# A change to a kernel

A Trainium2 kernel in Tile for eight cores. Each change is traced through the code before it is run; then its result is given, and at the end why.

## The inputs

From the reference program:

~~~python
D_MODEL = 2048
BATCH = 1
SEQ = 256
DEPTH = 1
PLE_DIM = 256
D_MIX = D_MODEL
MLSTM_HEADS = 4
MLSTM_HEAD_DIM = (D_MIX // 2) // MLSTM_HEADS
MLSTM_WIDTH = MLSTM_HEADS * MLSTM_HEAD_DIM
MLSTM_CHUNK = 64
FOX_HEADS = 8
FOX_HEAD_DIM = (D_MIX - MLSTM_WIDTH) // FOX_HEADS
FOX_WIDTH = FOX_HEADS * FOX_HEAD_DIM
FOX_BLOCK = 128
D_FF = ((8 * D_MODEL // 3 + 255) // 256) * 256
CONV_WIDTH = 3
EPS = 1e-6
IN_SIZES = (MLSTM_WIDTH, MLSTM_WIDTH, MLSTM_WIDTH, MLSTM_WIDTH, MLSTM_HEADS, MLSTM_HEADS,
            FOX_WIDTH, FOX_WIDTH, FOX_WIDTH, FOX_HEADS)
IN_TOTAL = sum(IN_SIZES)
kernel_name = "hymba_style_mlstm_fox_convffn_ple"
_drawn_inputs = setup_float32
def setup_float32(seed: int = 0) -> dict:
    key = jax.random.key(0)
    ks = jax.random.split(key, 20)
    nrm = jax.random.normal
    f32 = jnp.float32
    x = nrm(ks[0], (BATCH, SEQ, D_MODEL), f32)
    p = nrm(ks[1], (DEPTH, BATCH, SEQ, PLE_DIM), f32)
    mix_norm_g = 1.0 + 0.02 * nrm(ks[2], (DEPTH, D_MODEL), f32)
    w_in = nrm(ks[3], (DEPTH, D_MODEL, IN_TOTAL), f32) * D_MODEL ** -0.5
    m_i_bias = 0.1 * nrm(ks[4], (DEPTH, MLSTM_HEADS), f32)
    m_f_bias = jnp.linspace(3.0, 6.0, MLSTM_HEADS, dtype=f32)[None, :] + 0.01 * nrm(ks[5], (DEPTH, MLSTM_HEADS), f32)
    mlstm_gate_bias = jnp.concatenate([m_i_bias, m_f_bias], axis=-1)
    mlstm_out_g = 1.0 + 0.02 * nrm(ks[6], (DEPTH, MLSTM_WIDTH), f32)
    fox_q_g = 1.0 + 0.02 * nrm(ks[7], (DEPTH, FOX_HEAD_DIM), f32)
    fox_k_g = 1.0 + 0.02 * nrm(ks[8], (DEPTH, FOX_HEAD_DIM), f32)
    fox_f_bias = jnp.linspace(1.0, 5.0, FOX_HEADS, dtype=f32)[None, :] + 0.01 * nrm(ks[9], (DEPTH, FOX_HEADS), f32)
    w_out = nrm(ks[10], (DEPTH, D_MIX, D_MODEL), f32) * D_MIX ** -0.5
    ffn_norm_g = 1.0 + 0.02 * nrm(ks[11], (DEPTH, D_MODEL), f32)
    w_up = nrm(ks[12], (DEPTH, D_MODEL, 2 * D_FF), f32) * D_MODEL ** -0.5
    conv_w = nrm(ks[13], (DEPTH, CONV_WIDTH, D_FF), f32) * CONV_WIDTH ** -0.5
    conv_b = 0.02 * nrm(ks[14], (DEPTH, D_FF), f32)
    w_down = nrm(ks[15], (DEPTH, D_FF, D_MODEL), f32) * D_FF ** -0.5
    ple_norm_g = 1.0 + 0.02 * nrm(ks[16], (DEPTH, D_MODEL), f32)
    w_ple_gate = nrm(ks[17], (DEPTH, D_MODEL, D_MODEL), f32) * D_MODEL ** -0.5
    w_ple_proj = nrm(ks[18], (DEPTH, PLE_DIM, D_MODEL), f32) * PLE_DIM ** -0.5
    return {"x": x, "p": p, "mix_norm_g": mix_norm_g, "w_in": w_in,
            "mlstm_gate_bias": mlstm_gate_bias, "mlstm_out_g": mlstm_out_g,
            "fox_q_g": fox_q_g, "fox_k_g": fox_k_g, "fox_f_bias": fox_f_bias,
            "w_out": w_out, "ffn_norm_g": ffn_norm_g, "w_up": w_up, "conv_w": conv_w,
            "conv_b": conv_b, "w_down": w_down, "ple_norm_g": ple_norm_g,
            "w_ple_gate": w_ple_gate, "w_ple_proj": w_ple_proj}
def setup_float32(seed=0):
    import zlib
    import numpy as np
    out = dict(_drawn_inputs(seed))
    spreads = {}
    factors = {'mlstm_out_g': 7.57,
     'fox_q_g': 8.0,
     'fox_k_g': 8.0,
     'ffn_norm_g': 4.192,
     'conv_b': 5.95,
     'ple_norm_g': 8.0}
    for name, (base, spread) in spreads.items():
        noise = np.random.default_rng([zlib.crc32(name.encode()), seed]).standard_normal(out[name].shape)
        drawn = base * np.exp(spread * noise) if base else spread * noise
        out[name] = __import__('jax').numpy.asarray(drawn.astype(out[name].dtype))
    for name, factor in factors.items():
        out[name] = (out[name] * factor).astype(out[name].dtype)
    return out
def setup_inputs():
    return {k: jnp.asarray(v).astype(jnp.bfloat16) for k, v in setup_float32(0).items()}
~~~

## The kernel

This version passes the check below. Parts that the changes do not touch are left out, as marked.

~~~python
import numpy as np
import concourse.bass as bass
from concourse import mybir
from concourse.libnrt import PhysicalAddress, get_dma_mask_from_physical, logical_to_physical_core_id
BF = mybir.dt.bfloat16
F32 = mybir.dt.float32
ACT = mybir.ActivationFunctionType
OP = mybir.AluOpType
AX = mybir.AxisListType
ALL8 = ("core_a", "core_b", "hbm")
EPS = 1e-6
BIG = 1e30
FF = 704
def input_shard_spec():
    return {
        "w_in": (None, "hbm", None),
        "mix_norm_g": (None, "hbm"),
        "mlstm_out_g": (None, ALL8),
        "w_out": (None, None, ALL8),
        "ffn_norm_g": (None, ALL8),
        "conv_w": (None, None, ALL8),
        "conv_b": (None, ALL8),
# ... lines 23 to 27 left out
def kernel(tc, ins, outs):
# ... lines 29 to 31 left out
    V, S, P, T, Q = nc.vector, nc.scalar, nc.gpsimd, nc.tensor, nc.sync
    ET = mybir.EngineType
    SQ_EPS = float(np.sqrt(EPS))
    CH = ((0, 128), (128, 64), (192, 64))
    tri_np = np.zeros((128, 256), np.float32)
    tri_np[:, 0:128] = np.triu(np.ones((128, 128), np.float32))
    tri_np[:, 128:256] = 1.0
    tri_tab = nc.inline_tensor(tri_np, name="tri_tab")
# ... lines 40 to 50 left out
    ):
# ... lines 52 to 57 left out
        }
        def pack(o, sizes):
            for name, n in sizes:
                offs_of[name] = o
                o += (n + 31) // 32 * 32
        pack(53248, (("dg", 1024), ("lnb", 1024), ("vbb", 1024), ("fr", 2048), ("fsq", 1024), ("fv_", 2048), ("qn", 512),
                     ("kn", 512), ("av", 1024), ("Fm", 1024), ("Fm0", 512), ("jm", 768), ("dm", 512), ("W", 1536),
                     ("mqk", 2048), ("trif", 1024), ("s_f", 1024), ("s_m", 2056)))
        pack(53248, (("abuf", 6144), ("act", 3072), ("base_0", 1024), ("base_1", 1024), ("base_2", 1024), ("gt_0", 1024),
                     ("gt_1", 1024), ("gt_2", 1024), ("hprj_0", 1024), ("hprj_1", 1024), ("hprj_2", 1024), ("s6_0", 512),
                     ("s6_1", 512), ("s6_2", 512)))
        def st(shape, dtype, name):
            if name in offs_of:
                return ov.tile(shape, dtype, name=name, offset=offs_of[name])
            return sb.tile(shape, dtype, name=name)
        def ps(dtype=F32):
            return pp.tile([128, 512 if dtype == F32 else 1024], dtype, name="ps", tag="ps")
        def table(i):
            S.add_instruction(mybir.InstLoadActFuncSet(name=nc.get_next_instruction_name(), act_func_set_id=i))
# ... lines 77 to 82 left out
        identf = st([128, 128], F32, "identf")
        ident = st([128, 128], BF, "ident")
        onesf = st([128, 128], F32, "onesf")
        ones = st([128, 128], BF, "ones")
        zf = st([128, 128], F32, "zf")
        maskts = st([128, 128], F32, "maskts")
# ... lines 89 to 101 left out
        def load(out, in_, deep=1):
            i = Q.dma_start(out=out, in_=in_)
            if deep == 0:
                return i
            inflight.append((i, 2 * int(np.prod(out.shape))))
            total = 0
            for n, (prev, size) in enumerate(reversed(inflight)):
                if total >= 780000:
                    if len(inflight) > 10:
                        tc.add_manual_dep(i.ins, prev.ins.name, sync, reason="loads in flight")
                    break
                total += size
            return i
        def groups_of(n, g):
            return [(k, min(k + g, n)) for k in range(0, n, g)]
        x = ins["x"]
        xt = st([128, 2, 1024], BF, "xt")
# ... lines 119 to 122 left out
        S.dma_start(out=mixg[:], in_=ins["mix_norm_g"][0].rearrange("(k p) -> p k", p=128))
        S.dma_start(out=trif[:], in_=tri_tab[:, :])
        wi = ins["w_in"][0].rearrange("(k p) c -> p k c", p=128)
        wz = {}
        def load_in(name, base):
            t = st([128, 8, 2, 128], BF, "w_" + name)
            wz[name] = t
            for lo, hi in ((0, 3), (3, 6), (6, 8)):
                load(
                    out=t[:, lo:hi].rearrange("p k h c -> p k (h c)"),
                    in_=wi[:, lo:hi, bass.ds(q_hm * 256 + base, 256)],
                )
        load_in("fq", 4104)
        load_in("fk", 5128)
        wg = st([128, 8, 10], BF, "wg")
# ... lines 138 to 152 left out
        S.dma_start(out=cols[:, 0:1], in_=ins["fox_q_g"][0].rearrange("(p o) -> p o", o=1))
        S.dma_start(out=cols[:, 1:2], in_=ins["fox_k_g"][0].rearrange("(p o) -> p o", o=1))
        S.dma_start(out=cols[:, 2:3], in_=ins["mlstm_out_g"][0].rearrange("(p o) -> p o", o=1))
        S.dma_start(out=cols[:, 4:6], in_=ins["ffn_norm_g"][0].rearrange("(k p) -> p k", p=128))
        S.dma_start(out=cols[:, 6:8], in_=ins["ple_norm_g"][0].rearrange("(k p) -> p k", p=128))
        pt = st([128, 2, 256], BF, "pt")
        wpj = st([128, 2, 256], BF, "wpj")
        load(out=pt[:], in_=ins["p"][0, 0].rearrange("(b t) c -> t b c", t=128))
        load(out=wpj[:], in_=ins["w_ple_proj"][0].rearrange("(k p) c -> p k c", p=128))
        wo = st([128, 16, 256], BF, "wo")
        wor = ins["w_out"][0].rearrange("(k p) c -> p k c", p=128)
        for k, e in groups_of(16, 3):
            load(out=wo[:, k:e], in_=wor[:, k:e])
        xc = st([128, 2, 256], BF, "xc")
        load(out=xc[:], in_=xr[:, :, bass.ds(q_pid * 256, 256)])
        cwr = st([4, 704], BF, "cwr")
        load(out=cwr[0:3, :], in_=ins["conv_w"][0], deep=0)
        load(out=cwr[3:4, :], in_=ins["conv_b"][0:1, :], deep=0)
        wu = st([128, 16, 1408], BF, "wu")
        wur = ins["w_up"][0].rearrange("(k p) c -> p k c", p=128)
        later = []
        def defer(out, in_):
            later.append((out, in_))
        def issue(n, cause):
            for i in range(min(n, len(later))):
                out_, in_ = later.pop(0)
                d = load(out=out_, in_=in_)
                if i == 0 and cause is not None:
                    tc.add_manual_dep(d.ins, cause.ins.name, sync, reason="loads behind an exchange")
        def load_up(dst, src, n, kk):
            for k, e in groups_of(16, kk):
                defer(wu[:, k:e, dst:dst + n], wur[:, k:e, bass.ds(q_pid * FF + src, n)])
        load_up(0, 0, 256, 3)
        load_up(768, 5632, 256, 3)
        load_up(704, 5632 + 640, 64, 8)
        load_up(256, 256, 256, 3)
        load_up(768 + 256, 5632 + 256, 256, 3)
        load_up(512, 512, 192, 4)
        load_up(768 + 512, 5632 + 512, 128, 6)
        wd = st([128, 6, 2048], BF, "wd")
        wdr = ins["w_down"][0, 0:640, :].rearrange("(k p) c -> p k c", p=128)
        for c in range(0, 2048, 512):
            for k, e in ((0, 2), (2, 4), (4, 5)):
                defer(wd[:, k:e, c:c + 512], wdr[:, k:e, c:c + 512])
            defer(wd[0:64, 5, c:c + 512], ins["w_down"][0, 640:704, c:c + 512])
# ... lines 198 to 203 left out
        r_m = st([128, 1028], BF, "r_m")
        r_o = st([128, 256], BF, "r_o")
        r_v = [st([128, 384], BF, f"r_v{b}") for b in range(2)]
        e1 = [[st([128, 8, 128], BF, f"e1{n}_{c}") for n in "mf"] for c in range(2)]
        e2 = [[st([128, 8, 128], BF, f"e2_{c}{j}") for j in range(2)] for c in range(2)]
        e2s = [st([128, 8, 2], BF, f"e2s_{c}") for c in range(2)]
        rd = [st([128, 8, 2 * n], BF, f"rd_{c}") for c, (_, n) in enumerate(CH)]
        e3 = [st([128, 8, 2 * n], BF, f"e3_{c}") for c, (_, n) in enumerate(CH)]
        e3s = [st([128, 8, 2], BF, f"e3s_{c}") for c in range(3)]
        e4 = [st([n, 8, 256], BF, f"e4_{c}") for c, (_, n) in enumerate(CH)]
        shared = [r_f, r_g, r_m, r_o, *r_v, *e1[0], *e1[1], *e2[0], *e2[1], *e2s, *rd, *e3, *e3s, *e4]
        with tc.collective(replica_groups=groups, shared_outs=[t[:] for t in shared], sems=28) as cc:
            n_sem = [0]
            def sem():
                n_sem[0] += 1
                return cc.sems[n_sem[0] - 1]
            def swap_send(dst, src):
                s_ = sem()
                inc = 0
                for arm in tc.SwitchCoreId([ET.Pool], n=128):
                    peer = logical_to_physical_core_id(arm.logical ^ 1)
                    to = PhysicalAddress.from_phys(peer)
                    mask = get_dma_mask_from_physical(arm.pa.phys, peer)
                    inc = bin(mask).count("1")
                    cc.remote_dma(dst, src, remote_sem=s_, pid=to.pnc, routing_id=to.rid, dma_engine_mask=mask)
                cc.wait_inc(s_, inc, acquire=[dst])
            def cast(dst, src, **pat):
                s_ = sem()
                inc = cc.remote_dma_broadcast_einops(dst, src, remote_sem=s_, **(pat or {"repeat": "R p f -> S p R f"}))
                return lambda: cc.wait_inc(s_, inc, acquire=[dst])
            def gather(dst, src):
                cast(dst, src)()
            def keep_warm(n, w=128):
                pw = ps()
                for _ in range(n):
                    T.matmul(pw[:, 0:w], lhsT=ones[:], rhs=warm[:, 0:w], start=True, stop=True)
            with tc.manual_schedule(engines={ET.PE, ET.DVE, ET.Activation}):
# ... lines 241 to 324 left out
                def in_m(i, nm, h):
                    for k in range(8):
                        T.matmul(pm[i][:, h * 256:(h + 1) * 256], lhsT=wz[nm][:, k, h, :], rhs=xT[:, k, :],
                                 start=k == 0, stop=k == 7)
                        if k < 7:
                            T.matmul(pm[i][:, h * 256:h * 256 + 1], lhsT=wz[nm][:, k, h, :], rhs=xlo[:, k:k + 1],
                                     start=False, stop=False)
                        if k == 6:
                            T.matmul(pm[i][:, h * 256:h * 256 + 1], lhsT=wz[nm][:, 7, h, :], rhs=xlo[:, 7:8],
                                     start=False, stop=False)
                def in_m_lo(i):
                    V.tensor_tensor(s_m[:, 1024 + 2 * i:1026 + 2 * i], pm[i][:, 0:512:256],
                                    s_m[:, i * 512:(i + 1) * 512:256], OP.subtract)
# ... lines 338 to 419 left out
                V.tensor_tensor_reduce(jm[:, 128:384], pts[:, 128:384], Fc[:, 1], scale=1.0, scalar=-3e38,
                                       op0=OP.subtract, op1=OP.max, accum_out=mx[:, 1:2])
                dm = st([128, 256], BF, "dm")
                for b in range(2):
                    S.activation(dm[:, b * 128:(b + 1) * 128], identf[:], ACT.Copy, scale=mx[:, b:b + 1])
                av = st([128, 256], F32, "av")
                V.tensor_tensor(av[:], pA[:, 0:256], Fc[:, 0], OP.subtract)
                Mb = st([128, 256], F32, "Mb")
                V.tensor_tensor_scan(Mb[:], av[:], av[:], 0.0, OP.max, OP.max)
                flo = st([128, 256], F32, "flo")
                P.tensor_tensor(flo[:], Fc[:, 0], Mb[:], OP.add)
                po = [ps(), ps()]
                s_o = st([128, 256], BF, "s_o")
                for sl, reg in ((0, t_opar), (1, t_par)):
                    for k in range(8):
                        T.matmul(po[sl][:, 0:256],
                                 lhsT=wz["mo"][:, k, bass.ds(reg, 1), :].rearrange("p o c -> p (o c)"),
                                 rhs=xT[:, k, :], start=k == 0, stop=k == 7)
                S.copy(s_o[:], po[0][:, 0:256])
                swap_send(r_o[:], s_o[:])
                W = st([128, 384], F32, "W")
                V.tensor_tensor(W[:, 0:128], Mb[:, 0:128], maskst[:], OP.subtract)
                V.tensor_tensor(W[:, 256:384], Mb[:, 128:256], maskst[:], OP.subtract)
                S.activation(W[:, 0:128], W[:, 0:128], ACT.Exp, bias=acol[:, 0:1], scale=-1.0)
                S.activation(W[:, 128:256], Mb[:, 128:256], ACT.Exp, bias=acol[:, 0:1], scale=-1.0)
                S.activation(W[:, 256:384], W[:, 256:384], ACT.Exp, bias=acol[:, 1:2], scale=-1.0)
                S.activation(flo[:], flo[:], ACT.Exp, scale=-1.0)
                pv = [ps(), ps()]
                s_v = [st([128, 384], BF, f"s_v{b}") for b in range(2)]
                def in_v(b, between=None, later=None):
                    for k in range(8):
                        T.matmul(pv[b][:, 0:256], lhsT=xT[:, k, b * 128:(b + 1) * 128],
                                 rhs=wz["mv"][:, k].rearrange("p h c -> p (h c)"), start=k == 0, stop=k == 7)
                    if between is not None:
                        between()
                    for sl, reg in ((0, t_opar), (1, t_par)):
                        if sl == 1 and later is not None:
                            later()
                        for k in range(8):
                            T.matmul(pv[b][:, 256 + sl * 128:384 + sl * 128], lhsT=xT[:, k, b * 128:(b + 1) * 128],
                                     rhs=wz["fv"][:, k, bass.ds(reg, 1), :].rearrange("p o c -> p (o c)"),
                                     start=k == 0, stop=k == 7)
                    i = S.activation(s_v[b][:], pv[b][:, 0:384], ACT.Copy, scale=rx[:, b:b + 1])
                    swap_send(r_v[b][:], s_v[b][:])
                    issue((3, 5)[b], i)
                in_v(0)
                in_v(1)
                pst = ps()
                T.matmul(pst[:, 0:256], lhsT=kn[:, 0:128], rhs=qn[:], start=True, stop=False)
                T.matmul(pst[:, 0:128], lhsT=ident[:], rhs=maskstb[:], start=False, stop=False)
                T.matmul(pst[:, 0:256], lhsT=nones[:], rhs=dm[:], start=False, stop=True)
                T.matmul(pst[:, 256:384], lhsT=kn[:, 128:256], rhs=qn[:, 128:256], start=True, stop=False)
                T.matmul(pst[:, 256:384], lhsT=ident[:], rhs=maskstb[:], start=False, stop=False)
                T.matmul(pst[:, 256:384], lhsT=nones[:], rhs=dm[:, 128:256], start=False, stop=True)
                pfT = st([128, 384], BF, "pfT")
                S.activation(pfT[:, 0:256], pst[:, 0:256], ACT.Exp, bias=nF[:, 0:1])
                S.activation(pfT[:, 256:384], pst[:, 256:384], ACT.Exp, bias=nF[:, 1:2])
                mqk = st([128, 4, 256], BF, "mqk")
                for i in range(2):
                    V.tensor_tensor(mqk[:, 2 * i:2 * i + 2].rearrange("p a t -> p (a t)"), pm[i][:],
                                    r_m[:, i * 512:(i + 1) * 512], OP.add)
                z0 = st([128, 4], F32, "z0")
                for i in range(2):
                    V.tensor_tensor(z0[:, 2 * i:2 * i + 2], pm[i][:, 0:512:256], r_m[:, i * 512:(i + 1) * 512:256], OP.add)
                V.tensor_tensor(z0[:], z0[:], r_m[:, 1024:1028], OP.add)
                z0l = st([128, 4], BF, "z0l")
                V.tensor_copy(mqk[:, :, 0], z0[:])
                V.tensor_tensor(z0l[:], z0[:], mqk[:, :, 0], OP.subtract)
                V.scalar_tensor_tensor(W[:, 0:256], W[:, 0:256], rx16[:, 0:1], rxb[:], OP.mult, OP.mult)
                V.scalar_tensor_tensor(W[:, 256:384], W[:, 256:384], rx16[:, 1:2], rxb[:, 128:256], OP.mult, OP.mult)
                osr = st([128, 256], F32, "osr")
                V.tensor_tensor(osr[:], po[1][:, 0:256], r_o[:], OP.add)
                P.tensor_tensor(osr[:], osr[:], rxb[:], OP.mult)
                P.tensor_scalar(osr[:], osr[:], -80.0, None, OP.max)
                S.activation(osr[:], osr[:], ACT.Exp, scale=-1.0)
                S.activation(osr[:], osr[:], ACT.Ln, bias=1.0)
                mv = st([128, 2, 2, 128], BF, "mv")
                fv = st([128, 2, 128], BF, "fv")
                hp = [st([128, 2, 128], BF, f"hp{b}") for b in range(2)]
                hsq = st([128, 2, 256], BF, "hsq")
                vv = st([128, 2, 128], F32, "vv")
                def vals(b):
                    V.scalar_tensor_tensor(mv[:, b].rearrange("p h c -> p (h c)"), pv[b][:, 0:256], rx[:, b:b + 1],
                                           r_v[b][:, 0:256], OP.mult, OP.add)
                    V.scalar_tensor_tensor(fv[:, b], pv[b][:, 384:512], rx[:, b:b + 1],
                                           r_v[b][:, 256:384], OP.mult, OP.add)
                def pv_mm(dst, l0, l1, pT, b):
                    if b == 0:
                        T.matmul(dst, lhsT=l0, rhs=pT[:, 0:128], start=True, stop=True)
                    else:
                        T.matmul(dst, lhsT=l0, rhs=pT[:, 128:256], start=True, stop=False)
                        T.matmul(dst, lhsT=l1, rhs=pT[:, 256:384], start=False, stop=True)
                pd = ps()
                def den(n, pT_):
                    for b in range(2):
                        pv_mm(pd[:, n * 256 + b * 128:n * 256 + b * 128 + 128], ones[:], ones[:], pT_, b)
                nn = st([128, 256], F32, "nn")
                rec = st([128, 256], F32, "rec")
                ph = [ps(), None]
                pq = [None, None]
                def attn_pv(b):
                    ph[b] = ph[b] or ps()
                    pq[b] = ps()
                    for i, reg in enumerate((t_par, t_opar)):
                        pv_mm(ph[b][:, i * 128:(i + 1) * 128],
                              *[mv[:, r, bass.ds(reg, 1), :].rearrange("p o c -> p (o c)") for r in range(2)], pmT, b)
                    pv_mm(pq[b][:, 0:128], fv[:, 0], fv[:, 1], pfT, b)
                def attn_sq(b):
                    S.activation(hsq[:, b], ph[b][:, 0:256], ACT.Square)
                def attn_fox(b):
                    i = V.tensor_tensor(hp[b][:, 1], pq[b][:, 0:128], rec[:, b * 128:b * 128 + 128], OP.mult)
                    w = cast(e1[b][1][:], hp[b][:, 1])
                    if b == 1:
                        issue(2, i)
                    return w
                def attn_sum(b):
                    for i in range(2):
                        T.matmul(pw[:, b * 128:b * 128 + 128], lhsT=ones[:], rhs=hsq[:, b, i * 128:(i + 1) * 128], start=i == 0, stop=i == 1)
                pS = ps()
                T.matmul(pS[:, 0:256], lhsT=mqk[:, 2, 0:128], rhs=mqk[:, 0, :], start=True, stop=False)
                for d in range(2):
                    T.matmul(pS[0:1, 0:1], lhsT=mqk[:, 2 + d, 0:1], rhs=z0l[:, d:d + 1], start=False, stop=False)
                    T.matmul(pS[0:1, 0:1], lhsT=z0l[:, 2 + d:3 + d], rhs=mqk[:, d, 0:1], start=False, stop=False)
                T.matmul(pS[:, 0:256], lhsT=mqk[:, 3, 0:128], rhs=mqk[:, 1, :], start=False, stop=True)
                for d in range(2):
                    T.matmul(pS[:, 256:384], lhsT=mqk[:, 2 + d, 128:256], rhs=mqk[:, d, 128:256], start=d == 0, stop=d == 1)
                pmT = st([128, 384], BF, "pmT")
                V.tensor_tensor(pmT[:], pS[:, 0:384], W[:], OP.mult)
                ptp = ps(BF)
                for k in range(2):
                    for b in range(2):
                        T.transpose(ptp[:, k * 256 + b * 128:k * 256 + b * 128 + 128], pt[:, b, k * 128:(k + 1) * 128], ident[:])
                pT = st([128, 2, 256], BF, "pT")
                S.copy(pT[:].rearrange("p k t -> p (k t)"), ptp[:, 0:512])
                vals(0)
                den(1, pfT)
                den(0, pmT)
                S.activation(rec[:], pd[:, 256:512], ACT.Ln)
                attn_pv(0)
                V.scalar_tensor_tensor(nn[:], pd[:, 0:256], -1.0, flo[:], OP.mult, OP.max)
                S.activation(rec[:], rec[:], ACT.Exp, scale=-1.0)
                vals(1)
                wf0 = attn_fox(0)
                attn_pv(1)
                attn_sq(0)
                attn_sq(1)
                wf1 = attn_fox(1)
                V.tensor_tensor(nn[:], pd[:, 0:256], nn[:], OP.max)
                V.scalar_tensor_tensor(nn[:], nn[:], EPS, nn[:], OP.mult, OP.mult)
                pw = ps()
                attn_sum(0)
                attn_sum(1)
                rows = [slice(b * 128, b * 128 + 128) for b in range(2)]
                for b in range(2):
                    V.scalar_tensor_tensor(vv[:, b], pw[:, rows[b]], 1.0 / 256, nn[:, rows[b]], OP.mult, OP.add)
                    S.activation(vv[:, b], vv[:, b], ACT.Ln)
                for b in range(2):
                    V.scalar_tensor_tensor(vv[:, b], vv[:, b], 0.5, osr[:, rows[b]], OP.mult, OP.add)
                    S.activation(vv[:, b], vv[:, b], ACT.Exp, scale=-1.0)
                wm = []
                for b in range(2):
                    i = V.scalar_tensor_tensor(hp[b][:, 0], ph[b][:, 0:128], outg, vv[:, b], OP.mult, OP.mult)
                    wm.append(cast(e1[b][0][:], hp[b][:, 0]))
                issue(2, i)
                hprj = [st([n, 256], F32, f"hprj_{c}") for c, (_, n) in enumerate(CH)]
                pj_ = [ps(), ps()]
                ppj = [pj_[0][:, 0:256], pj_[0][:, 256:512], pj_[1][:, 0:256]]
                for c, (t0, n) in enumerate(CH):
                    for k in range(2):
                        T.matmul(ppj[c][0:n], lhsT=pT[:, k, t0:t0 + n], rhs=wpj[:, k], start=k == 0, stop=k == 1)
                keep_warm(10, 256)
                x1 = [st([128, 2, 128], F32, f"x1_{b}") for b in range(2)]
                x1g = [st([128, 256], BF, f"x1g_{b}") for b in range(2)]
                x1c = [st([128, 2], BF, f"x1c_{b}") for b in range(2)]
                x1s = [st([128, 2, 128], BF, f"x1s_{b}") for b in range(2)]
                py = [None, None]
                def outproj_fox(b):
                    py[b] = [ps(), ps()]
                    for j in range(2):
                        T.matmul(py[b][j][:, 0:128], lhsT=xc[:, b, j * 128:(j + 1) * 128], rhs=ident[:], start=True, stop=False)
                    for j in range(2):
                        for k in range(8, 16):
                            T.matmul(py[b][j][:, 0:128], lhsT=wo[:, k, j * 128:(j + 1) * 128],
                                     rhs=e1[b][1][:, k - 8], start=False, stop=False)
                def outproj_m(b, j):
                    d = py[b][j][:, 0:128]
                    for k in range(8):
                        T.matmul(d, lhsT=wo[:, k, j * 128:(j + 1) * 128],
                                 rhs=e1[b][0][:, k], start=False, stop=k == 7)
                    i = V.tensor_scalar(x1g[b][:, j * 128:(j + 1) * 128], d, cf[:, 4 + j:5 + j], None, OP.mult)
                    S.activation(x1s[b][:, j], d, ACT.Square)
                    w = cast(e2[b][j][:], x1g[b][:, j * 128:(j + 1) * 128])
                    if b == 1 and j == 1:
                        issue(100, i)
                    return w
                def outproj_keep(b):
                    for j in range(2):
                        S.copy(x1[b][:, j], py[b][j][:, 0:128])
                def outproj_sum(b):
                    pq = ps()
                    for j in range(2):
                        T.matmul(pq[:, 0:1], lhsT=x1s[b][:, j], rhs=ones[:, 0:1], start=j == 0, stop=j == 1)
                    V.tensor_copy(x1c[b][:, 0:1], pq[:, 0:1])
                    V.tensor_tensor(x1c[b][:, 1:2], pq[:, 0:1], x1c[b][:, 0:1], OP.subtract)
                    return cast(e2s[b][:], x1c[b][:])
                abuf = st([128, 6, 256], F32, "abuf")
                act = st([128, 6, 256], BF, "act")
# ... lines 627 to 629 left out
                def ffn_scale_col(b):
                    c = rsum[:, b:b + 1]
                    V.tensor_reduce(c, e2s[b][:], AX.XY, OP.add)
                    V.tensor_scalar(c, c, 1.0 / 2048, EPS, OP.mult, OP.add)
                    P.tensor_tensor(c, c, mh[:], OP.pow)
                    V.tensor_scalar(dr[:, b], identf[:], c, None, OP.mult)
                def ffn_scale_row(b):
                    pr = ps()
                    T.matmul(pr[:, 0:128], lhsT=onesf[:], rhs=dr[:, b], start=True, stop=True)
                    V.tensor_copy(r1b[:, b], pr[:, 0:128])
                def up(j, b, between=None):
                    pu = ps()
                    offs = (j * 128, 768 + j * 128) if j < 5 else (640,)
                    for i, o in enumerate(offs):
                        for k in range(16):
                            r, h = k % 8, k // 8
                            if between is not None and i == 1 and k == 0:
                                between()
                            T.matmul(pu[:, i * 128:(i + 1) * 128], lhsT=wu[:, 2 * r + h, o:o + 128],
                                     rhs=e2[b][h][:, r], start=k == 0, stop=k == 15)
                    return pu
                def glu_a(j, b, pu):
                    n = 128 if j < 5 else 64
                    t0 = b * 128
                    pgate = pu[:, 128:256] if j < 5 else pu[64:128, 0:128]
                    rgate = r1b[:, b] if j < 5 else r1b[64:128, b]
                    gsb = rot.tile([128, 128], BF, name="gsb")
                    yb = rot.tile([128, 128], F32, name="yb")
                    a_ = abuf[0:n, j]
                    V.tensor_tensor(a_[:, t0:t0 + 128], pu[0:n, 0:128], r1b[0:n, b], OP.mult)
                    S.activation(yb[0:n], a_[:, t0:t0 + 128], ACT.Identity, scale=cw[0:n, j, 2:3], bias=cw[0:n, j, 3:4])
                    V.tensor_tensor(gsb[0:n], pgate, rgate, OP.mult)
                    return j, b, n, t0, a_, gsb, yb
                def glu_b(g):
                    j, b, n, t0, a_, gsb, yb = g
                    yg = rot.tile([128, 128], BF, name="yg")
                    for tap, d in ((1, 1), (0, 2)):
                        lo = d if b == 0 else 0
                        V.scalar_tensor_tensor(yb[0:n, lo:128], a_[:, t0 + lo - d:t0 + 128 - d], cw[0:n, j, tap:tap + 1],
                                               yb[0:n, lo:128], OP.mult, OP.add)
                    S.activation(yg[0:n], yb[0:n], ACT.Gelu)
                    return j, n, t0, gsb, yg
                def glu_c(g):
                    j, n, t0, gsb, yg = g
                    V.tensor_tensor(act[0:n, j, t0:t0 + 128], yg[0:n], gsb[0:n], OP.mult)
                wf0()
                outproj_fox(0)
                wf1()
                outproj_fox(1)
                wm[0]()
                cw = st([128, 6, 4], F32, "cw")
                pcw = ps()
                for j in range(6):
                    n = 128 if j < 5 else 64
                    T.matmul(pcw[0:n, j * 4:j * 4 + 4], lhsT=cwr[:, j * 128:j * 128 + n], rhs=ident[0:4, 0:4], start=True, stop=True)
                w0 = [outproj_m(0, 0), outproj_m(0, 1)]
                wm[1]()
                w1 = [outproj_m(1, 0)]
                w0.append(outproj_sum(0))
                w1.append(outproj_m(1, 1))
                outproj_keep(0)
                outproj_keep(1)
                for c, (t0, n) in enumerate(CH):
                    S.activation(hprj[c][:], ppj[c][0:n], ACT.Copy, scale=0.5)
                V.memset(act[64:128, 5, :], 0.0)
                V.tensor_copy(cw[:, 0:5].rearrange("p j f -> p (j f)"), pcw[:, 0:20])
                V.tensor_copy(cw[0:64, 5], pcw[0:64, 20:24])
                for w in w0:
                    w()
                table(10)
                pu0 = up(0, 0, lambda: w1.append(outproj_sum(1)))
                for w in w1:
                    w()
                ffn_scale_col(0)
# ... lines 704 to 714 left out
                pu1 = up(1, 1)
                g1 = glu_a(1, 1, pu1)
                glu_c(h1)
                h0 = glu_b(g0)
                h1 = glu_b(g1)
                glu_c(h0)
                last = h1
                for n, (j, b) in enumerate(((5, 0), (2, 0), (3, 0), (4, 0), (5, 1), (2, 1), (3, 1), (4, 1))):
                    g0 = glu_a(j, b, up(j, b))
                    if last is not None:
                        glu_c(last)
                    last = glu_b(g0)
                    if n == 0:
                        V.memset(wd[64:128, 5, :], 0.0)
                    if n in (3, 7):
                        glu_c(last)
                        last = None
                sd = [st([128, 8, 2 * n], BF, f"sd_{c}") for c, (_, n) in enumerate(CH)]
                x2 = [st([128, 2, n], F32, f"x2_{c}") for c, (_, n) in enumerate(CH)]
                def down(c, lo, hi):
                    t0, n = CH[c]
                    per = 512 // (2 * n)
                    for m0 in range(lo, hi, per):
                        pdn = ps()
                        for i in range(2 * per):
# ... lines 740 to 744 left out
                        if m0 % (2 * per) == 0:
                            V.tensor_copy(dst, pdn[:])
                        else:
                            S.copy(dst, pdn[:])
                    if hi == 8:
                        return cast(rd[c][:], sd[c][:], rearrange="R p S f -> S p R f")
                s5 = [st([128, 2 * n], BF, f"s5_{c}") for c, (_, n) in enumerate(CH)]
                s5c = [st([128, 2], BF, f"s5c_{c}") for c in range(3)]
                x2s = [st([128, 2, n], BF, f"x2s_{c}") for c, (_, n) in enumerate(CH)]
                base = [st([n, 256], F32, f"base_{c}") for c, (_, n) in enumerate(CH)]
                def resid(c):
                    t0, n = CH[c]
                    b, o = t0 // 128, t0 % 128
                    px = ps()
                    for r in range(8):
                        T.matmul(px[:, 0:2 * n], lhsT=ident[:], rhs=rd[c][:, r], start=r == 0, stop=r == 7)
                    V.tensor_tensor(x2[c][:], px[:, 0:2 * n].rearrange("p (j t) -> p j t", j=2), x1[b][:, :, o:o + n], OP.add)
                    for j in range(2):
                        V.tensor_scalar(s5[c][:, j * n:(j + 1) * n], x2[c][:, j], cf[:, 6 + j:7 + j], None, OP.mult)
                    w1 = cast(e3[c][:], s5[c][:])
                    S.activation(x2s[c][:], x2[c][:], ACT.Square)
                    return w1
# ... lines 767 to 782 left out
                def ple_mm(c, k0, k1):
                    n = CH[c][1]
                    if k0 == 0:
                        pgt[c] = ps()
                    for k in range(k0, k1):
                        T.matmul(pgt[c][0:n, 0:256], lhsT=e3[c][:, k // 2, (k % 2) * n:(k % 2) * n + n], rhs=wgt[:, k],
                                 start=k == 0, stop=k == 15)
                def ple_scale(c):
                    n = CH[c][1]
                    V.tensor_reduce(ssum[c][:], e3s[c][0:n], AX.XY, OP.add)
                    V.tensor_scalar(ssum[c][:], ssum[c][:], 4.0 / 2048, 4.0 * EPS, OP.mult, OP.add)
                    P.tensor_tensor(ssum[c][:], ssum[c][:], mh[0:n], OP.pow)
                def ple_out(c):
                    n = CH[c][1]
                    S.activation(gt[c][:], pgt[c][0:n, 0:256], ACT.Tanh, scale=ssum[c][:])
                    V.tensor_tensor(gt[c][:], gt[c][:], hprj[c][:], OP.mult)
                    V.tensor_tensor(s6[c][:], gt[c][:], base[c][:], OP.add)
                    return cast(e4[c][:], s6[c][:])
# ... lines 801 to 839 left out
~~~

## The check

Each version is built for the chip and then run in the instruction-level simulator with its race detector on. The run must end, and the outputs must be finite and agree with the reference within bounds. A version can fail by a data race, a semaphore race, a deadlock, NaN or inf, wrong values, a read of memory that it has not written, or a refusal by the build. The simulator fills memory that was never written with NaN and refuses most reads of bytes that still belong to an earlier tile. Tile gives a tile its slot at its first write; tiles of one tag take their slots in the order in which the code first writes them, while other ready work may be reordered; a deadlock over slots is found when the kernel is built.

## Change 1, to the kernel above

~~~diff
--- before.py
+++ after.py
@@ -127,7 +127,7 @@
         def load_in(name, base):
             t = st([128, 8, 2, 128], BF, "w_" + name)
             wz[name] = t
-            for lo, hi in ((0, 3), (3, 6), (6, 8)):
+            for lo, hi in ((0, 3), (3, 6), (6, 8)) if name == "fq" else ((0, 4), (4, 8)):
                 load(
                     out=t[:, lo:hi].rearrange("p k h c -> p k (h c)"),
                     in_=wi[:, lo:hi, bass.ds(q_hm * 256 + base, 256)],
@@ -169,6 +169,7 @@
         load(out=cwr[0:3, :], in_=ins["conv_w"][0], deep=0)
         load(out=cwr[3:4, :], in_=ins["conv_b"][0:1, :], deep=0)
         wu = st([128, 16, 1408], BF, "wu")
+        wu2 = wu[:].rearrange("p k (a c) -> p k a c", a=2)
         wur = ins["w_up"][0].rearrange("(k p) c -> p k c", p=128)
         later = []
         def defer(out, in_):
@@ -183,12 +184,12 @@
             for k, e in groups_of(16, kk):
                 defer(wu[:, k:e, dst:dst + n], wur[:, k:e, bass.ds(q_pid * FF + src, n)])
         load_up(0, 0, 256, 3)
-        load_up(768, 5632, 256, 3)
-        load_up(704, 5632 + 640, 64, 8)
+        load_up(704, 5632, 256, 3)
         load_up(256, 256, 256, 3)
-        load_up(768 + 256, 5632 + 256, 256, 3)
+        load_up(704 + 256, 5632 + 256, 256, 3)
         load_up(512, 512, 192, 4)
-        load_up(768 + 512, 5632 + 512, 128, 6)
+        load_up(704 + 512, 5632 + 512, 192, 4)
+        issue(4, None)
         wd = st([128, 6, 2048], BF, "wd")
         wdr = ins["w_down"][0, 0:640, :].rearrange("(k p) c -> p k c", p=128)
         for c in range(0, 2048, 512):
@@ -461,9 +462,9 @@
                                      start=k == 0, stop=k == 7)
                     i = S.activation(s_v[b][:], pv[b][:, 0:384], ACT.Copy, scale=rx[:, b:b + 1])
                     swap_send(r_v[b][:], s_v[b][:])
-                    issue((3, 5)[b], i)
+                    if b == 0:
+                        issue(3, i)
                 in_v(0)
-                in_v(1)
                 pst = ps()
                 T.matmul(pst[:, 0:256], lhsT=kn[:, 0:128], rhs=qn[:], start=True, stop=False)
                 T.matmul(pst[:, 0:128], lhsT=ident[:], rhs=maskstb[:], start=False, stop=False)
@@ -474,6 +475,12 @@
                 pfT = st([128, 384], BF, "pfT")
                 S.activation(pfT[:, 0:256], pst[:, 0:256], ACT.Exp, bias=nF[:, 0:1])
                 S.activation(pfT[:, 256:384], pst[:, 256:384], ACT.Exp, bias=nF[:, 1:2])
+                ptp = ps(BF)
+                for k in range(2):
+                    for b in range(2):
+                        T.transpose(ptp[:, k * 256 + b * 128:k * 256 + b * 128 + 128], pt[:, b, k * 128:(k + 1) * 128], ident[:])
+                pT = st([128, 2, 256], BF, "pT")
+                S.copy(pT[:].rearrange("p k t -> p (k t)"), ptp[:, 0:512])
                 mqk = st([128, 4, 256], BF, "mqk")
                 for i in range(2):
                     V.tensor_tensor(mqk[:, 2 * i:2 * i + 2].rearrange("p a t -> p (a t)"), pm[i][:],
@@ -487,12 +494,6 @@
                 V.tensor_tensor(z0l[:], z0[:], mqk[:, :, 0], OP.subtract)
                 V.scalar_tensor_tensor(W[:, 0:256], W[:, 0:256], rx16[:, 0:1], rxb[:], OP.mult, OP.mult)
                 V.scalar_tensor_tensor(W[:, 256:384], W[:, 256:384], rx16[:, 1:2], rxb[:, 128:256], OP.mult, OP.mult)
-                osr = st([128, 256], F32, "osr")
-                V.tensor_tensor(osr[:], po[1][:, 0:256], r_o[:], OP.add)
-                P.tensor_tensor(osr[:], osr[:], rxb[:], OP.mult)
-                P.tensor_scalar(osr[:], osr[:], -80.0, None, OP.max)
-                S.activation(osr[:], osr[:], ACT.Exp, scale=-1.0)
-                S.activation(osr[:], osr[:], ACT.Ln, bias=1.0)
                 mv = st([128, 2, 2, 128], BF, "mv")
                 fv = st([128, 2, 128], BF, "fv")
                 hp = [st([128, 2, 128], BF, f"hp{b}") for b in range(2)]
@@ -529,12 +530,12 @@
                 def attn_fox(b):
                     i = V.tensor_tensor(hp[b][:, 1], pq[b][:, 0:128], rec[:, b * 128:b * 128 + 128], OP.mult)
                     w = cast(e1[b][1][:], hp[b][:, 1])
-                    if b == 1:
-                        issue(2, i)
+                    if b == 0:
+                        issue(1, i)
                     return w
                 def attn_sum(b):
                     for i in range(2):
-                        T.matmul(pw[:, b * 128:b * 128 + 128], lhsT=ones[:], rhs=hsq[:, b, i * 128:(i + 1) * 128], start=i == 0, stop=i == 1)
+                        T.matmul(pw[b][:, 0:128], lhsT=ones[:], rhs=hsq[:, b, i * 128:(i + 1) * 128], start=i == 0, stop=i == 1)
                 pS = ps()
                 T.matmul(pS[:, 0:256], lhsT=mqk[:, 2, 0:128], rhs=mqk[:, 0, :], start=True, stop=False)
                 for d in range(2):
@@ -545,49 +546,46 @@
                     T.matmul(pS[:, 256:384], lhsT=mqk[:, 2 + d, 128:256], rhs=mqk[:, d, 128:256], start=d == 0, stop=d == 1)
                 pmT = st([128, 384], BF, "pmT")
                 V.tensor_tensor(pmT[:], pS[:, 0:384], W[:], OP.mult)
-                ptp = ps(BF)
-                for k in range(2):
-                    for b in range(2):
-                        T.transpose(ptp[:, k * 256 + b * 128:k * 256 + b * 128 + 128], pt[:, b, k * 128:(k + 1) * 128], ident[:])
-                pT = st([128, 2, 256], BF, "pT")
-                S.copy(pT[:].rearrange("p k t -> p (k t)"), ptp[:, 0:512])
+                osr = st([128, 256], F32, "osr")
+                V.tensor_tensor(osr[:], po[1][:, 0:256], r_o[:], OP.add)
                 vals(0)
-                den(1, pfT)
-                den(0, pmT)
-                S.activation(rec[:], pd[:, 256:512], ACT.Ln)
-                attn_pv(0)
-                V.scalar_tensor_tensor(nn[:], pd[:, 0:256], -1.0, flo[:], OP.mult, OP.max)
-                S.activation(rec[:], rec[:], ACT.Exp, scale=-1.0)
-                vals(1)
+                def denominators():
+                    den(1, pfT)
+                    den(0, pmT)
+                    S.activation(rec[:], pd[:, 256:512], ACT.Ln)
+                    S.activation(rec[:], rec[:], ACT.Exp, scale=-1.0)
+                    V.scalar_tensor_tensor(nn[:], pd[:, 0:256], -1.0, flo[:], OP.mult, OP.max)
+                    V.tensor_tensor(osr[:], osr[:], rxb[:], OP.mult)
+                    V.tensor_scalar(osr[:], osr[:], -80.0, None, OP.max)
+                def first_rows():
+                    attn_pv(0)
+                    attn_sq(0)
+                in_v(1, denominators, first_rows)
+                S.activation(osr[:], osr[:], ACT.Exp, scale=-1.0)
+                S.activation(osr[:], osr[:], ACT.Ln, bias=1.0)
                 wf0 = attn_fox(0)
-                attn_pv(1)
-                attn_sq(0)
-                attn_sq(1)
-                wf1 = attn_fox(1)
                 V.tensor_tensor(nn[:], pd[:, 0:256], nn[:], OP.max)
                 V.scalar_tensor_tensor(nn[:], nn[:], EPS, nn[:], OP.mult, OP.mult)
-                pw = ps()
+                pw = [ps(), ps()]
                 attn_sum(0)
-                attn_sum(1)
-                rows = [slice(b * 128, b * 128 + 128) for b in range(2)]
-                for b in range(2):
-                    V.scalar_tensor_tensor(vv[:, b], pw[:, rows[b]], 1.0 / 256, nn[:, rows[b]], OP.mult, OP.add)
+                def attn_norm(b):
+                    r = slice(b * 128, b * 128 + 128)
+                    V.scalar_tensor_tensor(vv[:, b], pw[b][:, 0:128], 1.0 / 256, nn[:, r], OP.mult, OP.add)
                     S.activation(vv[:, b], vv[:, b], ACT.Ln)
-                for b in range(2):
-                    V.scalar_tensor_tensor(vv[:, b], vv[:, b], 0.5, osr[:, rows[b]], OP.mult, OP.add)
+                    V.scalar_tensor_tensor(vv[:, b], vv[:, b], 0.5, osr[:, r], OP.mult, OP.add)
                     S.activation(vv[:, b], vv[:, b], ACT.Exp, scale=-1.0)
-                wm = []
-                for b in range(2):
                     i = V.scalar_tensor_tensor(hp[b][:, 0], ph[b][:, 0:128], outg, vv[:, b], OP.mult, OP.mult)
-                    wm.append(cast(e1[b][0][:], hp[b][:, 0]))
-                issue(2, i)
+                    w = cast(e1[b][0][:], hp[b][:, 0])
+                    issue(2, i)
+                    return w
+                wm = [attn_norm(0)]
                 hprj = [st([n, 256], F32, f"hprj_{c}") for c, (_, n) in enumerate(CH)]
                 pj_ = [ps(), ps()]
                 ppj = [pj_[0][:, 0:256], pj_[0][:, 256:512], pj_[1][:, 0:256]]
                 for c, (t0, n) in enumerate(CH):
                     for k in range(2):
                         T.matmul(ppj[c][0:n], lhsT=pT[:, k, t0:t0 + n], rhs=wpj[:, k], start=k == 0, stop=k == 1)
-                keep_warm(10, 256)
+                keep_warm(4, 256)
                 x1 = [st([128, 2, 128], F32, f"x1_{b}") for b in range(2)]
                 x1g = [st([128, 256], BF, f"x1g_{b}") for b in range(2)]
                 x1c = [st([128, 2], BF, f"x1c_{b}") for b in range(2)]
@@ -609,8 +607,8 @@
                     i = V.tensor_scalar(x1g[b][:, j * 128:(j + 1) * 128], d, cf[:, 4 + j:5 + j], None, OP.mult)
                     S.activation(x1s[b][:, j], d, ACT.Square)
                     w = cast(e2[b][j][:], x1g[b][:, j * 128:(j + 1) * 128])
-                    if b == 1 and j == 1:
-                        issue(100, i)
+                    if j == 1:
+                        issue((1, 100)[b], i)
                     return w
                 def outproj_keep(b):
                     for j in range(2):
@@ -639,13 +637,13 @@
                     V.tensor_copy(r1b[:, b], pr[:, 0:128])
                 def up(j, b, between=None):
                     pu = ps()
-                    offs = (j * 128, 768 + j * 128) if j < 5 else (640,)
+                    offs = (j * 128, 704 + j * 128) if j < 5 else (640,)
                     for i, o in enumerate(offs):
                         for k in range(16):
                             r, h = k % 8, k // 8
                             if between is not None and i == 1 and k == 0:
                                 between()
-                            T.matmul(pu[:, i * 128:(i + 1) * 128], lhsT=wu[:, 2 * r + h, o:o + 128],
+                            T.matmul(pu[:, i * 128:(i + 1) * 128], lhsT=wu[:, 2 * r + h, o:o + 128] if j < 5 else wu2[:, 2 * r + h, :, 640:704],
                                      rhs=e2[b][h][:, r], start=k == 0, stop=k == 15)
                     return pu
                 def glu_a(j, b, pu):
@@ -674,8 +672,12 @@
                     V.tensor_tensor(act[0:n, j, t0:t0 + 128], yg[0:n], gsb[0:n], OP.mult)
                 wf0()
                 outproj_fox(0)
-                wf1()
-                outproj_fox(1)
+                vals(1)
+                attn_pv(1)
+                attn_sq(1)
+                wf1 = attn_fox(1)
+                attn_sum(1)
+                wm.append(attn_norm(1))
                 wm[0]()
                 cw = st([128, 6, 4], F32, "cw")
                 pcw = ps()
@@ -683,10 +685,11 @@
                     n = 128 if j < 5 else 64
                     T.matmul(pcw[0:n, j * 4:j * 4 + 4], lhsT=cwr[:, j * 128:j * 128 + n], rhs=ident[0:4, 0:4], start=True, stop=True)
                 w0 = [outproj_m(0, 0), outproj_m(0, 1)]
+                wf1()
+                outproj_fox(1)
+                w0.append(outproj_sum(0))
                 wm[1]()
-                w1 = [outproj_m(1, 0)]
-                w0.append(outproj_sum(0))
-                w1.append(outproj_m(1, 1))
+                w1 = [outproj_m(1, 0), outproj_m(1, 1)]
                 outproj_keep(0)
                 outproj_keep(1)
                 for c, (t0, n) in enumerate(CH):
@@ -719,7 +722,7 @@
                 h1 = glu_b(g1)
                 glu_c(h0)
                 last = h1
-                for n, (j, b) in enumerate(((5, 0), (2, 0), (3, 0), (4, 0), (5, 1), (2, 1), (3, 1), (4, 1))):
+                for n, (j, b) in enumerate(((2, 0), (3, 0), (4, 0), (5, 0), (2, 1), (3, 1), (4, 1), (5, 1))):
                     g0 = glu_a(j, b, up(j, b))
                     if last is not None:
                         glu_c(last)
~~~

### Trace

1. Hunks in order.
   - `load_in`: weights other than "fq" load as two k-ranges, (0,4) and (4,8).
   - `wu2`: a view of `wu` `[128,16,1408]` with a=2, c=704.
   - `load_up`: the gate half now starts at 704, 32 groups in all; `issue(4, None)` is added.
   - `in_v`: only b==0 issues loads; the `in_v(1)` call moves later.
   - `ptp`/`pT` move up to follow `pfT`.
   - `osr` moves down, and its two Pool operations become Vector ones.
   - `attn_fox` issues 1 at b==0; `attn_sum` uses `pw[b]`.
   - The attention middle is reordered, with `denominators` and `first_rows` called inside `in_v(1)`, then `attn_norm`, then `keep_warm(4)`.
   - `outproj_m` issues `(1, 100)[b]` at j==1.
   - `up` uses offset 704, and `wu2` for j==5.
   - Second-half attention moves behind `outproj_fox(0)`; the waits `wf1` and `wm[1]` move.
   - The FFN loop puts j==5 last in each half.

2. `load_in`: (0,4) and (4,8) cover k=0..7 once each. The conditional expression binds over the whole iterable, so "fq" keeps three pieces. Every byte of `t` is still written.

3. Does every `wu` column have one writer, and the right one?
   - Up half: 0..255, 256..511, 512..703.
   - Gate half: 704..959, 960..1215, 1216..1407, from sources 5632, 5888 and 6144 (192 wide, ending at 6336 = 5632+704).
   - Largest DRAM column at pid 7: 4928+6336 = 11264 = 2*5632, the end of `w_up`.
   - For j=0 the gate reads 704..831; for j=4 it reads 1216..1343. Both match `up` columns 0 and 512.
   - For j==5, `wu2[:, k, :, 640:704]` gives columns 640..703, then 1344..1407. Output rows 0..63 are up and rows 64..127 are gate, which is what `pgate = pu[64:128, 0:128]` expects.

4. Is that stationary operand legal? It is one partition dimension plus [704,2] and [1,64], giving 128 columns. The partition dimension steps one row, and the later dimensions stay inside that row, as the Trainium skill's page on SBUF requires. The page on TensorE describes packed or strided fast weight loads and says nothing against a two-level column pattern. Some risk remains with the builder, which no printed line settles.

5. Are all deferred loads issued before they are read? The printed entries number 6*4 + 4*2 = 32 for `wu` and 16 for `wd`. `issue(4, None)` runs after the `load_up` calls, so it pops real entries, and `cause is not None` guards the dependency. Then come 3 (`in_v(0)`), 1 (`attn_fox(0)`), 2 (`attn_norm(0)`), 2 (`attn_norm(1)`), 1 (`outproj_m(0,1)`) and up to 100 (`outproj_m(1,1)`). The last precedes `up(0, 0, ...)`, so no `wu` read precedes its load. Each cause is an instruction just traced, none of which needs a later weight load, so the queue cannot wait on itself. Inside `in_v` the parameter `later` shadows the list, but `issue` reads its own enclosing `later`.

6. `in_v(1, denominators, first_rows)`, in TensorE order:
   - `pv[1][:, 0:256]`, closed at k=7.
   - `den(1)` and `den(0)` into `pd`.
   - `pv[1][:, 256:384]`, closed.
   - `attn_pv(0)` into `ph[0]` and `pq[0]`.
   - `pv[1][:, 384:512]`.

   Could a start flag clear an open group's written bits? The interposed matmuls use other tiles, and within `pv[1]` each column group is complete before the next start. By the page on PSUM only bits are cleared, not data, so finished sums survive.

7. Inputs of those callbacks. `den` needs `pfT` and `pmT`, both written before `in_v(1)`. `attn_pv(0)` uses only `l0`, so `mv[:, 0]` and `fv[:, 0]` from `vals(0)`, which precedes the call. The slices for r=1 are formed but not read when b==0. `attn_sq(0)` follows on ScalarE, then the copy to `s_v[1]`. None of these needs `r_v[1]`. The peer sends `r_v[0]` before waiting for anything that depends on this core's second half, so the swap does not form a cycle.

8. `osr`: the add reads `po[1]` in PSUM and `r_o` in SBUF, one PSUM input. The multiply and max now run on VectorE with SBUF operands; `rxb` was already a Pool operand, so it lies in SBUF. They precede the Exp and Ln, which precede `attn_norm(0)`. The formula is unchanged.

9. Second-half values. `vals(1)` now follows `outproj_fox(0)`, and `attn_pv(1)` follows it. `rec` is complete for all 256 columns from `denominators`; `nn` is finished before `attn_norm(0)`. `attn_sum(1)` follows `attn_sq(1)`, and `pw[1]` is first written there and read by `attn_norm(1)`. The name `pw` inside `keep_warm` is local, so the list is not replaced.

10. PSUM slots. The pool depth is in a left-out line; 8 banks is the ceiling. Live tiles at first writes, program order:
    - `pst`, `ptp`: `pm[0]`, `pm[1]`, `po[1]`, `pv[0]` plus these two, 6.
    - Around `first_rows`: `pv[1]`, `pd`, `ph[0]`, `pq[0]`; with `pw[0]`, 5.
    - After `attn_norm(0)`: `pv[1]`, two of `pj_`, the warm tile, two of `py[0]`, 6.
    - `attn_pv(1)` and `attn_sum(1)`: `pj_` 2, `py[0]` 2, `ph[1]`, `pq[1]`, `pw[1]`, 7, or 8 if `pv[1]` is still counted; its last reader `vals(1)` comes earlier anyway.
    - `outproj_sum(0)`: `pj_` 2, `py` 4, `pcw`, `pq`, exactly 8, with `ph[1]`, `pq[1]` and `pw[1]` released by `attn_norm(1)` before.

    The old order reached the same 8 at the same call. No first write waits for a reader that stands behind it on TensorE.

11. Do the delayed waits form a cycle across cores? The broadcasts go in the order fox(0), m(0), fox(1), m(1) on every core. Before `outproj_fox(0)` waits on `wf0`, each core has sent fox(0) and m(0), which depend only on the two swaps. fox(1) and m(1) need local work plus `r_v[1]`. Each broadcast still takes its own semaphore from `sem()`, and the number of calls is unchanged, so 28 still suffices. `wf1()` stands before `outproj_fox(1)`, and `wm[0]()` and `wm[1]()` before their `outproj_m`; no wait was lost.

12. Overlaid buffers. `hprj_0` at 68608 lies over `mqk` (67840..69887), and `act` over `qn` and `kn`. The last readers of those are the `pS` and `pst` matmuls, all still before `in_v(1)`. The late attention reads `mv`, `fv`, `pmT`, `pfT`, `osr`, `nn` and `rec`, none in the packed lists. Delaying it past the creation of `abuf` and `hprj` is harmless.

13. FFN order: (5,0) precedes (5,1), so the convolution's reach back into columns below 128 of `abuf[.,5]` is written. `glu_c(last)` at n=3 and n=7 now closes j=5. The memset of `wd[64:128, 5]` at n==0 still precedes `down`.

14. Weighing: no fault was found. The riskiest new access is the stationary read `wu2[:, 2 * r + h, :, 640:704]`; its bytes are closed by `load_up(512, 512, 192, 4)` and `load_up(704 + 512, 5632 + 512, 192, 4)`. The remaining doubt is builder acceptance of the two-level pattern and the full eight banks. The forecast is a pass.

Verdict before the run: it passes the check (chance of passing: 87 in 100).

### Result

The version was refused by the build.

~~~text
AssertionError: matmul: the stationary operand (lhsT) lowers to [[22528, 128], [704, 2], [1, 64]], which must be a [K, M] pattern with exactly one free dimension (got 3 dims including the partition dim); slice or rearrange lhsT so its free dims merge (the compiler back end: "RHS AP can only have one free dimension")
~~~

## Trying a fix

The message gives the lowered stationary operand as `[[22528, 128], [704, 2], [1, 64]]`: 16*1408 = 22528 elements per partition, then two blocks 704 apart, each 64 wide. That is `wu2[:, 2 * r + h, :, 640:704]` in `up` for j == 5, the only printed use of `wu2`. The operand may have one free dimension, and a step of 704 after a run of 64 cannot merge. The change moved the gate tail from column 704, beside the up tail at 640..703, to 1344..1407, so one contiguous slice no longer holds both. A repair must supply slices with one free dimension. Merged 192-column loads cannot make the tails adjacent, so two 64-column products per reduction step keep the new layout, with the gate placed in columns 128..255 of `pu`, as for the other blocks.

~~~diff
--- before.py
+++ after.py
@@ -170,5 +170,4 @@
         load(out=cwr[3:4, :], in_=ins["conv_b"][0:1, :], deep=0)
         wu = st([128, 16, 1408], BF, "wu")
-        wu2 = wu[:].rearrange("p k (a c) -> p k a c", a=2)
         wur = ins["w_up"][0].rearrange("(k p) c -> p k c", p=128)
         later = []
@@ -638,5 +637,6 @@
                 def up(j, b, between=None):
                     pu = ps()
-                    offs = (j * 128, 704 + j * 128) if j < 5 else (640,)
+                    m = 128 if j < 5 else 64
+                    offs = (j * 128, 704 + j * 128)
                     for i, o in enumerate(offs):
                         for k in range(16):
@@ -644,5 +644,5 @@
                             if between is not None and i == 1 and k == 0:
                                 between()
-                            T.matmul(pu[:, i * 128:(i + 1) * 128], lhsT=wu[:, 2 * r + h, o:o + 128] if j < 5 else wu2[:, 2 * r + h, :, 640:704],
+                            T.matmul(pu[0:m, i * 128:(i + 1) * 128], lhsT=wu[:, 2 * r + h, o:o + m],
                                      rhs=e2[b][h][:, r], start=k == 0, stop=k == 15)
                     return pu
@@ -650,6 +650,6 @@
                     n = 128 if j < 5 else 64
                     t0 = b * 128
-                    pgate = pu[:, 128:256] if j < 5 else pu[64:128, 0:128]
-                    rgate = r1b[:, b] if j < 5 else r1b[64:128, b]
+                    pgate = pu[0:n, 128:256]
+                    rgate = r1b[0:n, b]
                     gsb = rot.tile([128, 128], BF, name="gsb")
                     yb = rot.tile([128, 128], F32, name="yb")
~~~

Every stationary slice of `wu` is now contiguous, and for j == 5 the slices 640..703 and 1344..1407 produce 64 rows each. The up group closes before the gate group's start flag clears written bits, and its data stays. `glu_a` reads only rows 0..63, all written. No tile or PSUM slot is added. The remaining risk is a fault in the reordered attention or its eight live banks that the refusal hid. Chance of passing: 85 in 100.

The patched version passed the check.

The run confirms that the build accepts stationary slices with one free dimension and that the outputs agree, though the patched version was not run on a chip. The patch cures the fault for the check and keeps the merged loads, the new columns and the order. It gives up the single 128-column product for j == 5: each token block now takes 32 matmuls there instead of 16. Passing as a whole, it does not prove each reordering hunk alone.

## Why change 1 failed

The deciding rule comes from the build's own assertion on matmul: outside the FP8 DoubleRow modes, a stationary operand must lower to its contraction dimension and exactly one free dimension. Two runs of equal length merge into one dimension only when the step between them equals that length. Before the change the separate call `load_up(704, 5632 + 640, 64, 8)` met that condition, so a plain slice of `wu` served j == 5.

On a chip. The build refuses this version, so no program exists and nothing reaches a chip.

The trace in hindsight. Step 4 went wrong. It asked the right question about `wu2[:, 2 * r + h, :, 640:704]` and wrote down the right steps, [704,2] and [1,64]. It then closed on the partition-dimension rule for SBUF operands and on the remark about packed or strided fast weight loads. Neither point counts the free dimensions of the operand. Step 4 left the builder's acceptance as a risk that no printed line settled.

The printed code pointed the other way. The other printed stationary operands end in one free dimension. Those sliced with `bass.ds(reg, 1)` are even flattened with `.rearrange("p o c -> p (o c)")`, although the extra dimension has size one. The original also spent a separate `load_up` call to put 64 gate columns beside the up columns.

Step 3's column arithmetic holds, but a right set of columns did not make the pattern legal. Step 14 named this read as the riskiest and answered with who writes its bytes, a different question. It kept builder acceptance as a doubt, yet forecast a pass. Its other doubt, the full eight banks, did not come true: the patched version keeps that order and passed.

Step 11 also undercounts what the first broadcasts need: m(0) alone uses the received buffers `r_m`, `r_o` and `r_v[0]`, more than two swaps. That had no part in the refusal.

To carry over. When a change replaces a contiguous slice of a matmul's stationary operand by a view with a split axis, write out its step and count pairs and check that the free dimensions merge into one, here an outer step equal to the inner count.
